# A change to a kernel

A Trainium2 kernel in raw Bass. Each change is traced through the code before it is run; then its result is given, and at the end why.

## The inputs

From the reference program:

~~~python
D_MODEL = 1024
BATCH = 1
SEQ = 512
DEPTH = 2
GRID_W = 64
CTX_LEN = 256
N_AB = (DEPTH + 1) // 2
N_C = DEPTH // 2
A_HEADS = 8
A_KV_HEADS = 2
A_HEAD_DIM = 64
A_WIDTH = A_HEADS * A_HEAD_DIM
A_KV_WIDTH = A_KV_HEADS * A_HEAD_DIM
WINDOW = 128
Q_BLOCK = WINDOW
ROPE_BASE = 10000.0
B_WIDTH = D_MODEL // 2
CONV_W = 3
AB_IN_WIDTH = 2 * A_WIDTH + 2 * A_KV_WIDTH + 4 * B_WIDTH
AB_OUT_WIDTH = A_WIDTH + B_WIDTH
C_HEADS = 8
C_KEY_DIM = 128
C_VAL_DIM = D_MODEL // C_HEADS
C_F_WIDTH = C_HEADS * C_KEY_DIM
C_I_WIDTH = C_HEADS * C_VAL_DIM
C_IN_WIDTH = 3 * C_F_WIDTH + 2 * C_I_WIDTH
CHUNK = 32
DEEPNORM_ALPHA = (2 * DEPTH) ** 0.25
DEEPNORM_BETA = (8 * DEPTH) ** -0.25
LN_EPS = 1e-5
RMS_EPS = 1e-6
N_EVEN = (DEPTH + 1) // 2
N_ODD = DEPTH // 2
HEAD_DIM = 64
ATT_HEADS = D_MODEL // (2 * HEAD_DIM)
ATT_WIDTH = ATT_HEADS * HEAD_DIM
ROPE_DIM = HEAD_DIM // 4
ROPE_THETA = 500000.0
DILATED_BRANCHES = ((128, 1), (512, 4), (2048, 16))
ATT_BLOCK = 128
NEG_INF = -1e30
def setup_inputs(seed=0):
    out = dict(first_inputs(seed))
    for name, value in second_inputs(seed + 1).items():
        if name != "x":
            out[name + "_2"] = value
    return out
def setup_inputs(seed=0):
    import zlib
    import numpy as np
    out = dict(_drawn_inputs(seed))
    spreads = {}
    factors = {'ctx': 3.771,
     'sink_ab': 64.0,
     'gnorm_c': 6.724,
     's5_a_re_2': 200.0,
     'rg_conv_b_2': 3.287,
     'rg_b_r_2': 62.602,
     'rg_b_i_2': 26.327,
     's5_a_im_2': 30.32,
     's5_log_dt_2': 36.08,
     's5_b_re_2': 42.248,
     's5_b_im_2': 40.176,
     's5_c_re_2': 41.632,
     's5_c_im_2': 40.872}
    for name, (base, spread) in spreads.items():
        noise = np.random.default_rng([zlib.crc32(name.encode()), seed]).standard_normal(out[name].shape)
        drawn = base * np.exp(spread * noise) if base else spread * noise
        out[name] = __import__('jax').numpy.asarray(drawn.astype(out[name].dtype))
    for name, factor in factors.items():
        out[name] = (out[name] * factor).astype(out[name].dtype)
    return out
~~~

## The kernel

This version passes the check below. Parts that the changes do not touch are left out, as marked.

~~~python
from contextlib import ExitStack
import numpy as np
import concourse.bass as bass
from concourse import mybir
F32 = mybir.dt.float32
U32 = mybir.dt.uint32
I32 = mybir.dt.int32
ALU = mybir.AluOpType
ACT = mybir.ActivationFunctionType
AX = mybir.AxisListType
P = 128
D = 1024
KD = D // P
L = 512
LC = 256
TL = L // P
TC = LC // P
LT = L + LC
HEADS = 8
DH = 64
AW = HEADS * DH
# ... lines 22 to 27 left out
WC = 256
WSLOTS = 3
HH = 2
# ... lines 31 to 37 left out
    at, out = 0, {}
# ... lines 39 to 100 left out
def program(nc, a, out, stop=99):
    lay, tw = table_layout()
    ctx = ExitStack()
    with ctx:
        sems = {}
        def sem(name):
            if name not in sems:
                sems[name] = ctx.enter_context(nc.semaphore(name))
            return sems[name]
# ... lines 110 to 116 left out
        def view(at, *dims, name="part"):
            made_views[0] += 1
            t = nc.alloc_sbuf_tensor_at(f"{name}{made_views[0]}", [P, *dims], F32, offset=base + 4 * at)
            return t[(slice(None),) * (1 + len(dims))]
        TAB = view(take_words(tw), tw, name="tables")
        def tab(name, lo=0, hi=None):
# ... lines 123 to 127 left out
        SM = view(take_words(512), 512, name="small")
# ... lines 129 to 132 left out
        x_at = take_words(6 * D)
        X = view(x_at, 6, D, name="resid")
        ht_at = take_words(KD * LT)
        HT = view(ht_at, KD, LT, name="acts")
        wr_at = take_words(WSLOTS * KD * WC)
        WR = view(wr_at, WSLOTS, KD, WC, name="weights_raw")
# ... lines 139 to 143 left out
        filled = sem("psum_filled")
# ... lines 145 to 188 left out
        def c_slots(st):
# ... lines 190 to 200 left out
            at = [sum(share[:i]) for i in range(9)]
            return [halves[at[i]:at[i + 1]] for i in range(8)]
        EQK = view(w, 8, L, name="e_qk")
        EY = view(w + 16384, KD, L, name="e_y")
        EV = view(w + 4096, TL, AW, name="e_v")
        EU = view(w + 6144, 4, L, name="e_u")
        EPB = view(w + 8192, 2, L, name="e_probs")
        EPT = view(w + 9216, 2, L, name="e_probs_t")
        EOT = view(w + 10240, 2, AW, name="e_o")
        EROT = view(w + 8192, 2, L, name="e_rot")
        EPOS = view(w + 8192, L, name="e_pos")
        A1, A2 = view(w + 9216, L, name="e_arg"), view(w + 9728, L, name="e_arg")
        COSP, SINP = tab("cos_ax"), tab("sin_ax")
        s5 = w + 11264
        CH, PAIRS, SC_ = 4, 16, 32
        S5_STEPS = 4
        U_TOK = view(w + 6144, PAIRS, CH, SC_, name="s_u")
        U_T = view(bc_at, PAIRS, P, name="s_ut")
        SHR = [view(w + 6144 + 512 * i, 4, P, name="s_hr") for i in range(2)]
        SHI = [view(w + 7168 + 512 * i, 4, P, name="s_hi") for i in range(2)]
        SBR, SBI = view(gt_at, 4, P, name="s_br"), view(gt_at + 512, 4, P, name="s_bi")
# ... lines 222 to 243 left out
        C_DIAG, N_DIAG = view(w + 19456, TL, P, name="c_diag"), view(w + 20512, TL, P, name="n_diag")
# ... lines 245 to 252 left out
        W_HI = parts("weights_hi", hi_at, 2, KD, WC)
        W_LO = [parts(f"weights_lo{i}", wr_at + i * KD * WC, KD, WC) for i in range(WSLOTS)]
        H_HI, H_LO = parts("ab_in_hi", x_at, KD, LT), parts("ab_in_lo", ht_at, KD, LT)
# ... lines 256 to 259 left out
        OWN_HI = {"y10.0": Y1_HI[0], "y10.1": Y1_HI[1], "y11.0": Y1_HI[2], "y11.1": Y1_HI[1]}
        E_HI, E_LO = parts("e_out_hi", w + 11264, KD, L), parts("e_out_lo", w + 16384, KD, L)
        EW_HI = parts("e_weights_hi", ht_at + 4096, KD, WC)
# ... lines 263 to 273 left out
        splits = []
# ... lines 275 to 284 left out
        made = {"a": 0, "v": 0, "lo": 0}
        hi_of = {"a": (sem("w_hi_act"), []), "v": (sem("w_hi_dve"), [])}
        split_chunks = []
        split_no = {}
# ... lines 289 to 301 left out
            def link(self, ins):
                ins.then_inc(self.sem, 1)
                self.n += 1
                self.eng.wait_ge(self.sem, self.n)
        def read_of(label):
            _, e, k = units[label]
            return emptied[e], k
# ... lines 309 to 314 left out
        def fill_of(label):
            return own_fill.get(label, (filled, units[label][0] + 1))
# ... lines 317 to 330 left out
        V_C, V_CC, V_BADA, V_CONV, V_NPRE, V_NFFN = 0, 8, 16, 64, 76, 92
# ... lines 332 to 363 left out
        for unit in Y_UNITS[:-3]:
# ... lines 365 to 377 left out
        for u, unit in enumerate(a_woven):
# ... lines 379 to 393 left out
        def att_events(n, fill=()):
            for j in range(0, n + 2, 2):
# ... lines 396 to 404 left out
                for i in (j, j + 1) if j < n else ():
# ... lines 406 to 409 left out
                        yield "turn", j + 1
                    if i > j and i in fill:
# ... lines 412 to 421 stand in the diff
            c, l = [TL, TL + 1], list(range(TL))
            return c + l if d == 0 else c[::-1] + l[::-1]
# ... lines 424 to 426 left out
        def _(pe):
            def take(label, engine):
                n = len(order)
                if n >= 3:
                    e, k = units[order[n - 3]][1:]
                    pe.wait_ge(emptied[e], k)
                by_engine[engine] += 1
                units[label] = (n, engine, by_engine[engine])
                order.append(label)
                return ring[n % 3]
# ... lines 437 to 443 left out
            def used_with_unit():
                released.append((filled, len(order)))
            def used_now(last):
                last.then_inc(wused, 1)
                released.append((wused, 1 + sum(x is wused for x, _ in released)))
            def gemm_f(name, wt, c0, n, ctx_on, eng, lat_on=True, pieces=None, lhs=None, rhs=HT):
                wv = chunk(pieces or cols(wt, c0, n))
                lhs = lhs or (lambda wv, k, m: wv[:, k, m * P:(m + 1) * P])
                mts = n // P
                if lat_on:
                    ps = take(name + ".lat", eng)
                    for m in range(mts):
                        for k in range(KD):
                            last = pe.matmul(ps[:, m * L:(m + 1) * L], lhs(wv, k, m), rhs[:, k, 0:L],
                                             start=k == 0, stop=k == KD - 1)
                    last.then_inc(filled, 1)
                if ctx_on:
                    ps = take(name + ".ctx", eng)
                    for m in range(mts):
                        for k in range(KD):
                            last = pe.matmul(ps[:, m * LC:(m + 1) * LC], lhs(wv, k, m), rhs[:, k, L:LT],
# ... lines 465 to 471 stand in the diff
                split_chunks.append(n)
                w_hi, w_lo = OWN_HI[name] if name in OWN_HI else W_HI[:, len(splits) % 2], W_LO[n % WSLOTS]
                if name == "em1.0":
                    w_hi = EW_HI
                hi_done, hi_list = hi_of[by]
# ... lines 477 to 483 stand in the diff
                    last.then_inc(filled, 1)
                else:
                    tile_no[name, c, t] = 1 + len(tile_no)
                    last.then_inc(sem("tile_done"), 1)
            def out_wide(name, wt, yh, yl, tiles_ready=None, rows_ready=None, before=None, c0=0):
                for c in range(c0, 2):
                    pair = []
                    for ci in range(2):
                        rows = wt[ci * 512:(ci + 1) * 512, c * 512:(c + 1) * 512].rearrange("(k p) n -> p k n", p=P)
                        hi, lo = (wide(v) for v in split_chunk(f"{name}{c}.{ci}", [(None, 4, rows)], KD))
                        by_rows = rows_ready and c == 0
                        for t, ks in ([(t, (k,)) for k in range(4) for t in range(TL)] if by_rows else
# ... lines 496 to 498 left out
                            if by_rows and t == 0:
                                if before and 4 * ci + ks[0] == before[0]:
                                    before[1]()
                                pe.wait_ge(*rows_ready(4 * ci + ks[0]))
                            if tiles_ready and c == 0 and ci == 0:
                                pe.wait_ge(tiles_ready, t + 1)
                            o, ts = pair[t // 2][:, t % 2 * 512:(t % 2 + 1) * 512], slice(t * P, (t + 1) * P)
# ... lines 506 to 521 left out
            def turns_and_first(n, name, pieces, eng, tiles_made):
                for t in range(3):
                    norm_turn(n, t, N_DIAG)
                hi, lo = split_chunk(name, pieces, by="v")
                ps = take(name + ".lat", eng)
                for t0, ms in ((0, (0,)), (0, (1,)), (2, (0, 1))):
                    ts = slice(t0 * P, (t0 + 2) * P)
# ... lines 529 to 550 left out
            def split_f(name, pieces, eng, ctx_on, xh, xl, by="a", ready=None):
                hi, lo = split_chunk(name, pieces, by=by)
                for part, t0, n in ((".lat", 0, L), (".ctx", L, LC))[:2 if ctx_on else 1]:
                    ps = take(name + part, eng)
                    for m in range(2):
                        ms, o = slice(m * P, (m + 1) * P), ps[:, m * n:(m + 1) * n]
                        for k in range(KD):
                            if ready and m == 0:
                                pe.wait_ge(ready, (KD if t0 else 0) + k + 1)
                            pe.matmul(o, hi[:, k, ms], xh[:, k, t0:t0 + n], start=k == 0, stop=False)
                            pe.matmul(o, hi[:, k, ms], xl[:, k, t0:t0 + n], start=False, stop=False)
                            last = pe.matmul(o, lo[:, k, ms], xh[:, k, t0:t0 + n], start=False, stop=k == KD - 1)
                    last.then_inc(filled, 1)
                used_with_unit()
            def gemm_t(name, wt, c0, tiles, eng, act=HT, kts=(KD,)):
                groups = [g for g in (range(0, 4), range(4, 6)) if g.start < tiles]
                if len(kts) > 1:
                    ps = take(name + ".t0", eng)
                    k0 = 0
                    for ci, kt in enumerate(kts):
                        wv = chunk(cols(wt, c0, WC, k0, kt), kt)
# ... lines 572 to 583 left out
                wv = chunk(cols(wt, c0))
# ... lines 585 to 599 left out
            def mod_rows(l, j):
                mod_no[l, j] = len(chunks)
                wv = chunk(cols(a["w_ada"][l], j * WC))
# ... lines 603 to 631 left out
            def attention(kind, q_of, k_of, v_of, PB, PT, fill=None):
                n = NT_ATT[kind] * HEADS
                for what, i in att_events(n, FILLS[kind]):
                    qt, place = divmod(i, HEADS)
                    h = HEAD[kind][place]
                    if what == "fill":
# ... lines 638 to 643 stand in the diff
                            for ps, hd in both:
                                last = pe.matmul(ps[:, b * P:(b + 1) * P], q_of(hd, qt), k_of(hd, c0), start=True, stop=True)
                                if b == len(blocks) - 1:
                                    last.then_inc(filled, 1)
                    elif what == "scores":
                        pass
                    elif what == "turn":
# ... lines 651 to 680 left out
            def head_columns(at, c):
                return [(m * P + g * DH, DH, wab[:, at + (4 * g + 2 * c + m) * DH:at + (4 * g + 2 * c + m + 1) * DH]
                         .rearrange("(k p) n -> p k n", p=P)) for m in range(2) for g in range(2)]
            def head_rows(c):
# ... lines 685 to 693 stand in the diff
            mod_next(1)
            pe.wait_ge(sem("tables_in"), 32)
            pe.wait_ge(*read_of("kv.ctx"))
            for c, tl in enumerate(([(AQ, 0), (AQ, 1)], [(AQ, 2), (AQ, 3)], [(AKV, 0)])):
                ps = take(f"rope{c}", "v")
                for j, (src, i) in enumerate(tl):
# ... lines 700 to 716 left out
            def y_product(o, t, hi, lo):
                ts = slice(t * P, (t + 1) * P)
# ... lines 719 to 728 left out
                    pe.wait_ge(sem("y_lo"), t + 1)
# ... lines 730 to 732 left out
            def between(unit):
# ... lines 734 to 748 left out
                hi, lo = parts_of[nm, c]
                t0, n = ((0, L), (L, LC))[x]
                ps = take(f"{nm}{c}.{x}{m}", "v")
                ms = slice(m * P, (m + 1) * P)
# ... lines 753 to 769 left out
                        pe.wait_ge(sem("y_lo"), t + 1)
# ... lines 771 to 942 left out
            we = a["ev_w_in_2"][0]
# ... lines 944 to 967 left out
                pe.wait_ge(sem("s5_h"), st + 1)
# ... lines 969 to 983 left out
            for c in range(2):
                wv = chunk(cols(we, 3 * AW + c * WC))
# ... lines 986 to 1000 left out
            def e_rope(c):
                pe.wait_ge(*read_of(f"eqk{c}.lat"))
                ps = take(f"erope{c}", "v")
                for j in range(2):
                    last = pe.matmul(ps[:, j * L:(j + 1) * L], tab("rot_pt"), EQK[:, 2 * c + j, :], start=True, stop=True)
# ... lines 1006 to 1012 stand in the diff
                    for u in range(2):
                        s5_kernel(u)
# ... lines 1015 to 1023 stand in the diff
                    if c == 0:
                        e_weights["glu"] = wide(chunk([(None, 4, a["s5_w_glu_2"][0].rearrange("(k p) n -> p k n", p=P))], 4))
                    e_weights["ev", c] = chunk(cols(we, 2 * AW + c * WC))
                ps = take(f"ev{c}.{t}", "a")
                for k in range(KD):
                    last = pe.matmul(ps[:, 0:WC], HT[:, k, t * P:(t + 1) * P], e_weights["ev", c][:, k, :],
# ... lines 1030 to 1033 left out
            def glu_unit(m):
# ... lines 1035 to 1041 left out
                if m == 3:
                    used_with_unit()
            def yt_units():
                pe.wait_ge(*read_of("s5y3"))
                for u in range(2):
                    ps = take(f"yt{u}", "v")
                    for i in range(2):
                        for t in range(CH):
# ... lines 1050 to 1063 stand in the diff
                    for ci in range(2):
                        rows = a["ev_w_out_2"][0][ci * 512:(ci + 1) * 512, 0:512].rearrange("(k p) n -> p k n", p=P)
# ... lines 1066 to 1076 stand in the diff
                    values_unit(*unit[1:])
                elif unit[0] == "s5y":
                    s5_output(3)
                elif unit[0] == "yt":
                    yt_units()
                elif unit[0] == "glu":
# ... lines 1083 to 1089 stand in the diff
            for t in range(E_WOVEN, TL):
                em_unit(t)
            out_wide("em", a["ev_w_out_2"][0], E_HI, lambda y, ts: E_LO[:, y, ts], c0=1)
            if stop <= 3:
                return
            def ffn(l, n):
                for what, half, c in ffn_steps():
# ... lines 1097 to 1107 left out
                    for ci, kt in enumerate(DOWN[half]):
                        src = a["ffn_w_down_2"][l]
                        rows = src[(2 * c0 + f0) * P:(2 * c0 + f0 + kt) * P, c * 512:(c + 1) * 512].rearrange("(k p) n -> p k n", p=P)
                        hi, lo = (wide(v) for v in split_chunk(f"fm{l}{half}{c}.{ci}", [(None, kt, rows)], 2 * kt, "v"))
                        if c == 0:
                            pe.wait_ge(sem("f_hi"), l * (KF // 2) + c0 + (f0 + kt + 1) // 2)
                            pe.wait_ge(sem("f_lo"), l * (KF // 2) + c0 + (f0 + kt + 1) // 2)
                        for t in range(TL):
                            o = pair[t // 2][:, t % 2 * 512:(t % 2 + 1) * 512]
                            ts = slice(t * P, (t + 1) * P)
# ... lines 1118 to 1137 left out
            for nm, wt in (("r", a["rg_w_r_2"][0]), ("i", a["rg_w_i_2"][0])):
                wv = chunk([(0, WC, wt.rearrange("h (k p) j -> p (h k) j", p=P))])
# ... lines 1140 to 1161 left out
            sp.dma_start(X[:, TL:6, :], a["ctx"][0].rearrange("(t p) n -> p t n", p=P)).then_inc(sem("x_in"), 16)
# ... lines 1163 to 1175 left out
        def _(act):
# ... lines 1177 to 1240 left out
                act.activation(H_HI[:, i % KD, t0:t1], HT[:, i % KD, t0:t1], ACT.Copy).then_inc(sem("h_hi"), 1)
# ... lines 1242 to 1319 left out
                    act.dma_start(X[:, TL:6, :], a["ctx"][0].rearrange("(t p) n -> p t n", p=P)).then_inc(sem("ctx_again"), 16)
# ... lines 1321 to 1505 left out
            act.activation(pr(7), pr(7), ACT.Sin).then_inc(sem("s5_sc"), 1)
# ... lines 1507 to 1509 left out
            def square_part(i, c, t, src, junk):
                act.activation(junk[:, t % junk.shape[1], c * 512:(c + 1) * 512], src, ACT.Square, scale=INV_SQRT_D, accum_out=SUMS(t, c)).then_inc(sem("part_squares"), 1)
# ... lines 1512 to 1515 left out
            def square_x(n, t, junk):
                act.wait_ge(sem(f"x{n + 1}_ready"), t + 1)
                act.activation(junk[:, t % junk.shape[1], :], X[:, t, :], ACT.Square, scale=INV_SQRT_D, accum_out=X_SUM(t)).then_inc(sem("x_squares"), 1)
                act.wait_ge(sem("x_squares"), 4 * (n - 1) + t + 1)
                act.activation(PRE_INV(t), X_SUM(t), ACT.Sqrt, bias=EPS_RMS).then_inc(sem("x_roots"), 1)
            def squares(part, n, junk):
                for t in range(TL + 1):
                    if t < TL:
                        part(t)
                    if t and n:
                        square_x(n, t - 1, junk)
# ... lines 1527 to 1533 stand in the diff
                square_x(1, t, C_JUNK)
            act.wait_ge(sem("x2_ready"), 4)
            act.dma_start(EPOS.bitcast(I32), a["positions_2"][0].partition_broadcast(P)).then_inc(sem("pos_in"), 16)
            def s5_weights(k):
                act.wait_ge(*fill_of(f"sw{k}1"))
                act.activation(SWT[k][:, 8:16, :], bank(f"sw{k}1")[:, :].rearrange("p (j c) -> p j c", j=8),
                               ACT.Copy).then_inc(emptied["a"], 1)
            def s5_gelu(st):
                act.wait_ge(*fill_of(f"s5y{st}"))
                act.activation(SYG[:, :, P * st:P * (st + 1)].rearrange("p t (j c) -> p j t c", j=4),
                               bank(f"s5y{st}")[:, 0:512].rearrange("p (j t c) -> p j t c", j=4, t=CH),
                               ACT.Gelu_apprx_tanh).then_inc(emptied["a"], 1)
            for c in range(2):
                act.wait_ge(*fill_of(f"eu{c}"))
                act.activation(U_TOK[:, 8 * c:8 * c + 8, :, :].rearrange("p j s c -> p s j c"),
                               bank(f"eu{c}")[:, :].rearrange("p (s j c) -> p s j c", s=CH, j=8), ACT.Copy).then_inc(emptied["a"], 1)
            for k in range(2):
                s5_weights(k)
# ... lines 1552 to 1564 stand in the diff
                    _, c, t = unit
                    act.wait_ge(*fill_of(f"ev{c}.{t}"))
                    act.activation(EV[:, t, c * WC:(c + 1) * WC], bank(f"ev{c}.{t}")[:, 0:WC], ACT.Copy).then_inc(emptied["a"], 1)
                elif unit[0] == "s5y":
                    s5_gelu(3)
                    bcast_row(BC[:, 0, :], a["norm_mix_post_2"][0]).then_inc(sem("bc_in"), 16)
                    bcast_row(BC[:, 1, :], a["norm_ffn_post_2"][0]).then_inc(sem("bc_in"), 16)
                elif unit[0] == "glu":
                    m = unit[1]
                    act.wait_ge(*fill_of(f"glu{m}"))
# ... lines 1575 to 1597 stand in the diff
            squares(lambda t: out_squares(0, "em", 1, t, E_JUNK), 2, E_JUNK)
            if stop <= 3:
                return
            def x_hi_parts(index):
                for t in range(TL):
                    ts = slice(t * P, (t + 1) * P)
                    act.wait_ge(*read_of(f"n{index + 2}.{t}"))
                    act.activation(X_HI[:, :, ts], NT[:, :, ts], ACT.Copy).then_inc(sem("x_hi"), 1)
            def ffn(l, n):
                x_hi_parts(2 * l)
                for step, (what, half, c) in enumerate(ffn_steps()):
                    if what == "pair":
                        q = l * (KF // 2) + c
                        act.wait_ge(*fill_of(f"fg{l}.{c}.lat"))
# ... lines 1612 to 1615 left out
                        act.wait_ge(*read_of(f"fu{l}.{c}.lat"))
                        act.activation(F_HI[c - HALVES[half][0]][:, :, :], FSG[:, q % 2], ACT.Copy).then_inc(sem("f_hi"), 1)
                    else:
                        if half == 0:
                            for g in range(2):
                                act.wait_ge(*fill_of(f"fm{l}0{c}.{g}"))
                                act.activation(FX[:, 2 * g:2 * g + 2, c * 512:(c + 1) * 512],
                                               bank(f"fm{l}0{c}.{g}")[:, :].rearrange("p (t c) -> p t c", t=2), ACT.Copy).then_inc(emptied["a"], 1)
# ... lines 1624 to 1686 left out
        def _(dve):
# ... lines 1688 to 1721 left out
                dve.wait_ge(sem("bc_in"), bc_count)
# ... lines 1723 to 1760 left out
            def rope(label, x, n, cb, sb_, tmp, name, count):
                dve.wait_ge(*fill_of(label))
                ps = bank(label)
                ins = dve.tensor_tensor(tmp[:, 0:n, :], ps[:, 0:n * L].rearrange("p (m t) -> p m t", m=n), sb_(n), ALU.mult)
                ins.then_inc(emptied["v"], 1)
                dve.wait_ge(*read_of(label))
                link(dve.tensor_tensor(x, x, cb(n), ALU.mult))
                dve.tensor_tensor(x, x, tmp[:, 0:n, :], ALU.add).then_inc(sem(name), 1)
                dve.wait_ge(sem(name), count)
# ... lines 1770 to 2040 left out
            MS = SM[:, 160:192].rearrange("p (t h) -> p t h", t=TL)
# ... lines 2042 to 2100 left out
            def sine_args(ang, s_, c_, tmp, ready):
                link(dve.tensor_scalar(tmp, ang, 1.0 / TWO_PI, MAGIC, ALU.mult, ALU.add))
                link(dve.tensor_scalar(tmp, tmp, -MAGIC, None, ALU.add))
                link(dve.scalar_tensor_tensor(out=s_, in0=tmp, scalar=-C1, in1=ang, op0=ALU.mult, op1=ALU.add))
                link(dve.scalar_tensor_tensor(out=s_, in0=tmp, scalar=-C2, in1=s_, op0=ALU.mult, op1=ALU.add))
                link(dve.scalar_tensor_tensor(out=s_, in0=tmp, scalar=-C3, in1=s_, op0=ALU.mult, op1=ALU.add))
                link(dve.tensor_scalar(c_, s_, np.pi / 2, None, ALU.add))
                link(dve.tensor_scalar(tmp, c_, np.pi, TWO_PI, ALU.is_gt, ALU.mult))
                link(dve.tensor_tensor(c_, c_, tmp, ALU.subtract))
                link(dve.tensor_scalar(c_, c_, PI_, -PI_, ALU.min, ALU.max))
                dve.tensor_scalar(s_, s_, PI_, -PI_, ALU.min, ALU.max).then_inc(sem(ready), 1)
# ... lines 2112 to 2172 left out
            def y1_norm(t):
# ... lines 2174 to 2190 left out
            def tile_norms(made, n, diag, dst, v0):
                for t in range(TL):
                    made(t)
                    if n and t:
                        scaled_diag(n, t - 1, diag)
                if n:
                    normed(n, 0, dst, v0)
                    normed(n, 1, dst, v0)
                    scaled_diag(n, TL - 1, diag)
                    normed(n, 2, dst, v0)
                    normed(n, 3, dst, v0)
# ... lines 2202 to 2209 left out
            def out_weighted(i, name, c, t, G):
# ... lines 2211 to 2214 left out
                if (name, c) == ("em", 0):
                    ins.then_inc(emptied["v"], 1)
                    dve.wait_ge(*read_of(f"em0.{t}"))
# ... lines 2218 to 2220 left out
            def mixer_norm(i, name, count, G, ahead, n, v0):
                dve.wait_ge(sem("bc_in"), count)
# ... lines 2223 to 2226 left out
                def made(t):
                    out_weighted(i, name, 1, t, G)
                    updated(i, t, G)
                tile_norms(made, n, N_DIAG, NT, v0)
# ... lines 2231 to 2240 stand in the diff
                dve.wait_ge(*fill_of("s5c"))
                ps = bank("s5c")
# ... lines 2243 to 2246 left out
            def s5_readout():
                dve.wait_ge(sem("s5_h"), 1)
# ... lines 2249 to 2261 left out
            def s5_skips():
                for s in range(CH):
                    q = slice(32 * s, 32 * s + 32)
                    last = dve.tensor_tensor(SDG[q], IDENT[q, q].unsqueeze(1).to_broadcast([32, PAIRS, SC_]),
                                             SD[q].unsqueeze(2).to_broadcast([32, PAIRS, SC_]), ALU.mult)
                    for k in range(KD if s else 0):
                        dve.memset(HT[q, k, L:LT].rearrange("p (h n) -> p h n", h=2)[:, :, 0:32 * s], 0.0)
                link(last)
# ... lines 2270 to 2284 left out
            def s5_step(st):
                b, n = st % 2, P - 1
                er, ei = SCOS[:, 4 * st:4 * st + 4, :], SSIN[:, 4 * st:4 * st + 4, :]
                br, bi, hr, hi = SBR, SBI, SHR[b], SHI[b]
# ... lines 2289 to 2291 left out
                    dve.wait_ge(sem("s5_h"), st)
# ... lines 2293 to 2313 left out
                cr, ci, hr, hi = er[:, :, 0:n], ei[:, :, 0:n], hr[:, :, 1:P], hi[:, :, 1:P]
# ... lines 2315 to 2319 left out
                dve.tensor_tensor(hi, hi, SP2[:, :, 0:n], ALU.add).then_inc(sem("s5_h"), 1)
            def s5_powers():
# ... lines 2322 to 2325 left out
                for s in range(CH - 2, -1, -1):
# ... lines 2327 to 2331 left out
                    dve.tensor_tensor(re1, re1, SDG, ALU.subtract)
# ... lines 2333 to 2335 left out
                    re, im = re1, im1
                last.then_inc(sem("s5_bp"), 1)
# ... lines 2338 to 2368 stand in the diff
                    dve.tensor_scalar(EY[:, 4 + 2 * u:6 + 2 * u, :].rearrange("p i (m t) -> p i t m", t=CH),
                                      bank(f"yt{u}")[:, :].rearrange("p (i t m) -> p i t m", i=2, t=CH), 0.5, None,
                                      ALU.mult).then_inc(emptied["v"], 1)
            def gate_s5(ms):
                dve.wait_ge(*read_of("glu3"))
                for m in ms:
# ... lines 2375 to 2378 left out
            def e_woven(unit):
                if unit[0] == "yt":
                    yt_units()
                elif unit == ("ev", 0, 2):
                    gate_s5((0, 1))
                elif unit == ("ev", 1, 2):
                    gate_s5((2, 3))
                elif unit[0] == "em":
# ... lines 2387 to 2393 stand in the diff
                    made["v"] += 1
                    slot, kt, w_hi, loaded, count_, by, done, _ = splits[i]
                    if by == "a":
                        continue
                    dve.wait_ge(loaded, count_)
                    dve.wait_ge(*released[split_chunks[i - 2]])
                    dve.tensor_copy(w_hi[:, 0:kt, :], WR[:, slot, 0:kt, :]).then_inc(done, 1)
# ... lines 2401 to 2403 left out
            def ffn(l, i, count):
# ... lines 2405 to 2409 left out
                at = 0
                for what, half, c in ffn_steps():
                    at += 2 if what == "pair" else 3
                    if what == "pair":
# ... lines 2414 to 2416 left out
                        dve.wait_ge(*fill_of(f"fu{l}.{c}.lat"))
                        dve.wait_ge(*read_of(f"fg{l}.{c}.lat"))
                        dve.tensor_tensor(g, g, bank(f"fu{l}.{c}.lat")[:, :].rearrange("p (m t) -> p m t", m=2), ALU.mult).then_inc(emptied["v"], 1)
# ... lines 2420 to 2427 left out
                        dve.wait_ge(sem("bc_in"), count)
# ... lines 2429 to 2448 left out
                    def made(t):
# ... lines 2450 to 2507 left out
            for t in range(8):
                if t % 2 == 0:
                    dve.wait_ge(*read_of(f"rz{t // 2}.lat"))
# ... lines 2511 to 2516 left out
        def _(pool):
            def level_args(g):
# ... lines 2519 to 2527 left out
                pool.tensor_tensor(w4[:, :, :, 0, :], ref, p4[:, :, :, 0, :], ALU.subtract)
                pool.tensor_tensor(w4[:, :, :, 1, :], p4[:, :, :, 1, :], ref, ALU.subtract).then_inc(sem("hg_warg"), 1)
# ... lines 2530 to 2539 stand in the diff
                pool.wait_ge(sem("h_hi"), i + 1)
                pool.tensor_tensor(H_LO[:, i % KD, t0:t1], HT[:, i % KD, t0:t1], H_HI[:, i % KD, t0:t1], ALU.subtract).then_inc(sem("h_lo"), 1)
            lo_upto("bg1")
            for qt in range(6):
                ts = slice(qt * P, (qt + 1) * P)
# ... lines 2545 to 2549 left out
                pool.tensor_tensor(Y_LO[:, :, ts], AY[:, :, ts], Y_HI[:, :, ts], ALU.subtract).then_inc(sem("y_lo"), 1)
# ... lines 2551 to 2581 left out
            def s5_tables():
                link = pool_link
                def doubled(js, k):
                    n = 1 << k
                    lo, hi = slice(0, n), slice(n, 2 * n)
# ... lines 2587 to 2604 left out
            def x_lo_parts(index):
                for t in range(TL):
                    ts = slice(t * P, (t + 1) * P)
                    pool.wait_ge(sem("x_hi"), TL * index + t + 1)
                    pool.tensor_tensor(X_LO[:, :, ts], NT[:, :, ts], X_HI[:, :, ts], ALU.subtract).then_inc(sem("x_lo"), 1)
            def ffn(l):
# ... lines 2611 to 2617 left out
                at = 0
                for what, half, c in ffn_steps():
                    at += 2 if what == "pair" else 3
                    lo_upto(names[at])
                    if what == "pair":
# ... lines 2623 to 2625 left out
                        pool.tensor_tensor(F_LO[i][:, :, :], FSG[:, q % 2], F_HI[i][:, :, :], ALU.subtract).then_inc(sem("f_lo"), 1)
                    lo_upto(names[at + 1])
            def own_lo(name, dst, src, hi, n, cut, n0=0):
# ... lines 2629 to 2646 stand in the diff
            if stop >= 5:
                lo_upto("rx0")
                x_lo_parts(1)
                lo_upto("rz3")
                own_lo("rg_out", R_LO, RM, R_HI, 4, lambda v, t: v[:, t, :])
                lo_upto("om0.0")
# ... lines 2653 to 2663 left out
            if last <= 2:
                pool.wait_ge(sem("bc_in"), 64)
# ... lines 2666 to 2680 left out
~~~

## The check

Each version is built for the chip and then run in the instruction-level simulator with its race detector on. The run must end, and the outputs must be finite and agree with the reference within bounds. A version can fail by a data race, a semaphore race, a deadlock, NaN or inf, wrong values, a read of memory that it has not written, or a refusal by the build. The simulator fills memory that was never written with NaN and refuses most reads of bytes that still belong to an earlier tile.

## Change 1, to the kernel above

~~~diff
--- before.py
+++ after.py
@@ -412,10 +412,16 @@
                         yield "fill", i
         HEAD = {"A": (0, 4, 1, 5, 2, 6, 3, 7), "E": tuple(range(HEADS))}
         NT_ATT = {"A": TL + TC, "E": TL}
+        EQ_ORDER = (0, 2, 1, 3)
+        LO_BY_V = ("em0.0", "em0.1", "em1.0")
         E_FILL = {0: ("ev", 0, 0), 1: ("s5y",), 2: ("ev", 1, 0), 3: ("yt",), 4: ("glu", 0), 6: ("glu", 1), 8: ("ev", 0, 1),
                   10: ("ev", 1, 1), 12: ("glu", 2), 14: ("glu", 3), 16: ("ev", 0, 2), 18: ("ev", 1, 2), 20: ("ev", 0, 3),
                   22: ("ev", 1, 3), 26: ("em", 0), 28: ("em", 1), 30: ("em", 2)}
         E_FILL = {i: [unit] for i, unit in E_FILL.items()}
+        E_FILL[0].append(("rope",))
+        for i, parts_lo in {20: [("w_lo", "em0.0")], 22: [("y_lo", 0)], 24: [("w_lo", "em0.1")], 26: [("y_lo", 1)],
+                            28: [("y_lo", 2), ("y_lo", 3)], 30: [("w_lo", "em1.0")]}.items():
+            E_FILL[i] = parts_lo + E_FILL.get(i, [])
         E_WOVEN = 3
         FILLS = {"A": AB_FILL, "E": E_FILL}
         def hg_seq(d):
@@ -465,7 +471,7 @@
                                              start=k == 0, stop=k == KD - 1)
                     last.then_inc(filled, 1)
                 used_with_unit()
-            def split_chunk(name, pieces, kt=KD, by="a"):
+            def split_chunk(name, pieces, kt=KD, by="a", wait_lo=True):
                 chunk(pieces, kt)
                 n = len(chunks) - 1
                 split_no[name] = len(splits)
@@ -477,7 +483,13 @@
                 hi_list.append(name)
                 splits.append((n % WSLOTS, kt, w_hi, wload[n % WSLOTS], wcount[n % WSLOTS], by, hi_done, len(hi_list)))
                 pe.wait_ge(hi_done, len(hi_list))
-                pe.wait_ge(sem("w_lo"), len(splits))
+                if not wait_lo:
+                    return w_hi, w_lo
+                by_v = sum(x in split_no for x in LO_BY_V)
+                if name in LO_BY_V:
+                    pe.wait_ge(sem("w_lo_v"), by_v)
+                else:
+                    pe.wait_ge(sem("w_lo"), len(splits) - by_v)
                 return w_hi, w_lo
             def tile_end(last, name, c, t):
                 if t % 2:
@@ -638,6 +650,8 @@
                         for unit in FILLS[kind][i]:
                             fill(unit)
                     elif what == "scores" and i % 2 == 0:
+                        if kind == "E" and i in (0, 4):
+                            pe.wait_ge(sem("eroped"), 2 + i // 2)
                         blocks = att_blocks(kind, qt)
                         both = [(take(f"{kind}s{i + x}", "a"), HEAD[kind][place + x]) for x in range(2)]
                         for b, (c0, _, mask) in enumerate(blocks):
@@ -685,9 +699,29 @@
                 wt = a["w_out_ab"][0][:, c * WC:(c + 1) * WC]
                 return [("rows", (64 * g, 64 * g + 64, 0, 4), wt[256 * g:256 * g + 256, :].rearrange("(k p) n -> p k n", p=DH)) for g in range(2)] + \
                     [("rows", (0, P, 4, KD), wt[AW:D, :].rearrange("(k p) n -> p k n", p=P))]
-            for c in range(2):
-                split_f(f"q{c}", head_columns(0, c),
-                        "a", True, H_HI, H_LO, "a", None if c else sem("h_lo"))
+            hi, lo = split_chunk("q0", head_columns(0, 0), wait_lo=False)
+            ps = take("q0.lat", "a")
+            for n, (wv, act_parts, made_) in enumerate(((hi, H_HI, "h_hi"), (hi, H_LO, "h_lo"), (lo, H_HI, "h_hi"))):
+                if n == 2:
+                    pe.wait_ge(sem("w_lo"), len(splits))
+                for k in range(KD):
+                    pe.wait_ge(sem(made_), k + 1)
+                    for m in range(2):
+                        last = pe.matmul(ps[:, m * L:(m + 1) * L], wv[:, k, m * P:(m + 1) * P], act_parts[:, k, 0:L],
+                                         start=n == 0 and k == 0, stop=n == 2 and k == KD - 1)
+            last.then_inc(filled, 1)
+            ps = take("q0.ctx", "a")
+            for m in range(2):
+                ms, o = slice(m * P, (m + 1) * P), ps[:, m * LC:(m + 1) * LC]
+                for k in range(KD):
+                    if m == 0:
+                        pe.wait_ge(sem("h_lo"), KD + k + 1)
+                    pe.matmul(o, hi[:, k, ms], H_HI[:, k, L:LT], start=k == 0, stop=False)
+                    pe.matmul(o, hi[:, k, ms], H_LO[:, k, L:LT], start=False, stop=False)
+                    last = pe.matmul(o, lo[:, k, ms], H_HI[:, k, L:LT], start=False, stop=k == KD - 1)
+            last.then_inc(filled, 1)
+            used_with_unit()
+            split_f("q1", head_columns(0, 1), "a", True, H_HI, H_LO)
             split_f("kv", cols(wab, 512), "a", True, H_HI, H_LO)
             mod_next(0)
             split_f("ga0", head_columns(768, 0), "a", True, H_HI, H_LO)
@@ -1006,7 +1040,7 @@
                 last.then_inc(filled, 1)
             for st in range(S5_STEPS):
                 s5_input(st)
-                gemm_f(f"eqk{st}", we, st * WC, WC, False, "a")
+                gemm_f(f"eqk{EQ_ORDER[st]}", we, EQ_ORDER[st] * WC, WC, False, "a")
                 if st == 1:
                     pe.wait_ge(sem("s5_rep"), 2)
                     pe.wait_ge(sem("s5_cp"), 1)
@@ -1015,9 +1049,8 @@
                 if st > 1:
                     s5_output(st - 2)
                 if st:
-                    e_rope(st - 1)
+                    e_rope(EQ_ORDER[st - 1])
             s5_output(2)
-            e_rope(3)
             e_weights, em_parts = {}, []
             def values_unit(c, t):
                 if t == 0:
@@ -1050,14 +1083,14 @@
                             last = pe.transpose(ps[:, (CH * i + t) * P:(CH * i + t + 1) * P],
                                                 SYG[:, t, (2 * u + i) * P:(2 * u + i + 1) * P], IDENT)
                     last.then_inc(filled, 1)
-            def em_half(o, t, ci):
+            def em_half(o, t, ci, order_=(0, 1)):
                 hi, lo = em_parts[ci]
                 ts = slice(t * P, (t + 1) * P)
                 for k in range(4):
                     y = 4 * ci + k
-                    pe.matmul(o, E_HI[:, y, ts], hi[:, k, :], start=y == 0, stop=False)
+                    pe.matmul(o, E_HI[:, y, ts], hi[:, k, :], start=ci == order_[0] and k == 0, stop=False)
                     pe.matmul(o, E_HI[:, y, ts], lo[:, k, :], start=False, stop=False)
-                    last = pe.matmul(o, E_LO[:, y, ts], hi[:, k, :], start=False, stop=y == KD - 1)
+                    last = pe.matmul(o, E_LO[:, y, ts], hi[:, k, :], start=False, stop=ci == order_[1] and k == 3)
                 return last
             def em_unit(t):
                 if t == 0:
@@ -1066,11 +1099,14 @@
                         em_parts.append([wide(v) for v in split_chunk(f"em0.{ci}", [(None, 4, rows)], KD)])
                 ps = take(f"em0.{t}", "v")
                 pe.wait_ge(sem("ey_lo"), t + 1)
-                last = em_half(ps[:, 0:512], t, 0)
-                if t == TL - 1:
-                    used_now(last)
-                em_half(ps[:, 0:512], t, 1).then_inc(filled, 1)
-                if t == TL - 1:
+                if t < TL - 1:
+                    em_half(ps[:, 0:512], t, 0)
+                    em_half(ps[:, 0:512], t, 1).then_inc(filled, 1)
+                    return
+                em_half(ps[:, 0:512], t, 1, (1, 0))
+                pe.wait_ge(sem("ey_lo"), t + 2)
+                em_half(ps[:, 0:512], t, 0, (1, 0)).then_inc(filled, 1)
+                for ci in range(2):
                     used_with_unit()
             def e_between(unit):
                 if unit[0] == "ev":
@@ -1083,7 +1119,8 @@
                     glu_unit(unit[1])
                 elif unit[0] == "em":
                     em_unit(unit[1])
-            pe.wait_ge(sem("eroped"), 4)
+                elif unit[0] == "rope":
+                    e_rope(EQ_ORDER[3])
             attention("E", lambda h, qt: EQK[64 * (h % 2):64 * (h % 2) + 64, h // 2, qt * P:(qt + 1) * P],
                       lambda h, c0: EQK[64 * (h % 2):64 * (h % 2) + 64, 4 + h // 2, c0:c0 + P],
                       lambda h, vt: EV[:, vt, h * DH:(h + 1) * DH], EPB, EPT, e_between)
@@ -1527,7 +1564,7 @@
             def out_squares(i, name, c, t, junk):
                 act.wait_ge(*tile_done(name, c, t))
                 square_part(i, c, t, tile_bank(name, c, t), junk)
-            C_JUNK, E_JUNK, F_JUNK = (view(at, n, D, name="junk") for at, n in ((w + 17408, 1), (w + 15360, 1), (x_at + 4 * D, TL)))
+            C_JUNK, E_JUNK, F_JUNK = (view(at, n, D, name="junk") for at, n in ((w, 1), (w + 15360, 1), (x_at + 4 * D, TL)))
             for t in range(TL):
                 act.wait_ge(sem("y_var"), t + 1)
                 act.activation(SM[:, 96 + t:97 + t], SM[:, 105 + 2 * t:106 + 2 * t], ACT.Sqrt, bias=EPS_LN).then_inc(sem("y_root"), 1)
@@ -1552,13 +1589,16 @@
             for k in range(2):
                 act.activation(SBR4[k][:, :, :, :], SBB[k].unsqueeze(2).to_broadcast([P, PAIRS, CH, SC_]),
                                ACT.Copy).then_inc(sem("s5_rep"), 1)
-            act.wait_ge(sem("rope_arg"), 1)
-            link(act.activation(COSP, COSP, ACT.Sin))
-            act.activation(SINP, SINP, ACT.Sin).then_inc(sem("rope_tab"), 1)
-            for c in range(4):
+            for st, c in enumerate(EQ_ORDER):
+                if st == 1:
+                    act.wait_ge(*fill_of("sk1"))
                 pair(f"eqk{c}.lat", EQK, c, 0)
-                if c > 1:
-                    s5_gelu(c - 2)
+                if st == 0:
+                    act.wait_ge(sem("rope_arg"), 1)
+                    link(act.activation(COSP, COSP, ACT.Sin))
+                    act.activation(SINP, SINP, ACT.Sin).then_inc(sem("rope_tab"), 1)
+                if st > 1:
+                    s5_gelu(st - 2)
             s5_gelu(2)
             def e_woven(unit):
                 if unit[0] == "ev":
@@ -1575,23 +1615,26 @@
                     act.activation(EU[:, m, :], bank(f"glu{m}")[:, 0:L], ACT.Tanh).then_inc(emptied["a"], 1)
                 elif unit[0] == "em":
                     out_squares(0, "em", 0, unit[1], E_JUNK)
-            def y_hi_e(t):
+            def y_hi_e(t, ys=slice(0, KD)):
                 ts = slice(t * P, (t + 1) * P)
                 if t == 0:
                     act.wait_ge(sem("s5_out"), 4)
-                act.wait_ge(sem("E_normed"), t + 1)
-                act.activation(E_HI[:, :, ts], EY[:, :, ts], ACT.Copy).then_inc(sem("ey_hi"), 1)
+                if ys.start == 0:
+                    act.wait_ge(sem("E_normed"), t + 1)
+                act.activation(E_HI[:, ys, ts], EY[:, ys, ts], ACT.Copy).then_inc(sem("ey_hi"), 1)
             def e_ahead(i):
                 if i == 18:
                     hi_upto("em0.0")
-                elif i == 23:
+                elif i == 24:
                     hi_upto("em0.1")
-                elif i == 29:
+                elif i == 30:
                     hi_upto("em1.0")
-                elif i in (20, 22, 27):
-                    y_hi_e((20, 22, 27).index(i))
+                elif i in (20, 22, 26):
+                    y_hi_e((20, 22, 26).index(i))
+                elif i == 28:
+                    y_hi_e(3, slice(4, KD))
             attention("E", EPB, EPT, 0.125, False, e_ahead, e_woven)
-            y_hi_e(3)
+            y_hi_e(3, slice(0, 4))
             for t in range(E_WOVEN, TL):
                 out_squares(0, "em", 0, t, E_JUNK)
             hi_upto("em1.1")
@@ -2231,10 +2274,10 @@
             for t in range(TL):
                 last = y1_join(0, t)
             link(last)
+            dve.wait_ge(sem("bc_in"), 64)
+            tile_norms(y1_norm, 1, C_DIAG, HT, V_NPRE)
             s5_weights()
             s5_inputs()
-            dve.wait_ge(sem("bc_in"), 64)
-            tile_norms(y1_norm, 1, C_DIAG, HT, V_NPRE)
             if stop <= 2:
                 return
             def s5_turned_c():
@@ -2338,31 +2381,32 @@
                 dve.wait_ge(sem("s5_bp"), 1)
             s5_turned_c()
             s5_powers()
-            dve.wait_ge(sem("pos_in"), 16)
-            link(dve.tensor_copy(A1, EPOS.bitcast(I32)))
-            link(dve.tensor_scalar(A1, A1, colt(0), None, ALU.mult))
-            sine_args(A1, SINP, COSP, A2, "rope_arg")
-            dve.wait_ge(sem("rope_arg"), 1)
-            s5_skips()
             for k in range(2):
                 s5_turned(f"sw{k}0", SWT[k][:, 0:8, :])
             for u in range(2):
                 s5_turned(f"su2{u}", U_T[:, 8 * u:8 * u + 8, :])
             cosb = lambda n: COSP.unsqueeze(1).to_broadcast([P, n, L])
             sinb = lambda n: SINP.unsqueeze(1).to_broadcast([P, n, L])
+            def e_rope(n):
+                c = EQ_ORDER[n]
+                rope(f"erope{c}", EQK[:, 2 * c:2 * c + 2, :], 2, cosb, sinb, EROT, "eroped", n + 1)
             for st in range(S5_STEPS):
                 s5_step(st)
                 if st == 0:
+                    dve.wait_ge(sem("s5_h"), 1)
+                    dve.wait_ge(sem("pos_in"), 16)
+                    link(dve.tensor_copy(A1, EPOS.bitcast(I32)))
+                    link(dve.tensor_scalar(A1, A1, colt(0), None, ALU.mult))
+                    sine_args(A1, SINP, COSP, A2, "rope_arg")
+                    dve.wait_ge(sem("rope_arg"), 1)
                     s5_readout()
+                    s5_skips()
                     dve.wait_ge(sem("rope_tab"), 1)
                 if st == 1:
                     for u in range(2):
                         s5_kernel(u)
                 if st:
-                    c = st - 1
-                    rope(f"erope{c}", EQK[:, 2 * c:2 * c + 2, :], 2, cosb, sinb, EROT, "eroped", c + 1)
-            c = S5_STEPS - 1
-            rope(f"erope{c}", EQK[:, 2 * c:2 * c + 2, :], 2, cosb, sinb, EROT, "eroped", c + 1)
+                    e_rope(st - 1)
             def yt_units():
                 for u in range(2):
                     dve.wait_ge(*fill_of(f"yt{u}"))
@@ -2387,7 +2431,20 @@
                     if unit[1] == 0:
                         dve.wait_ge(sem("bc_in"), 96)
                     out_weighted(0, "em", 0, unit[1], EG)
+                elif unit[0] == "rope":
+                    e_rope(3)
+                elif unit[0] == "w_lo":
+                    slot, kt, w_hi, _, _, _, done, count_ = splits[split_no[unit[1]]]
+                    dve.wait_ge(done, count_)
+                    dve.tensor_tensor(W_LO[slot][:, 0:kt, :], WR[:, slot, 0:kt, :], w_hi[:, 0:kt, :], ALU.subtract).then_inc(sem("w_lo_v"), 1)
+                elif unit[0] == "y_lo":
+                    y_lo_e(unit[1], unit[1], slice(4 if unit[1] == TL - 1 else 0, KD))
+            def y_lo_e(n, t, ys):
+                ts = slice(t * P, (t + 1) * P)
+                dve.wait_ge(sem("ey_hi"), n + 1)
+                dve.tensor_tensor(E_LO[:, ys, ts], EY[:, ys, ts], E_HI[:, ys, ts], ALU.subtract).then_inc(sem("ey_lo"), 1)
             attention("E", EPB, EPT, 0.125, False, finish_e, e_woven)
+            y_lo_e(TL, TL - 1, slice(0, 4))
             def hi_upto(name):
                 while made["v"] <= split_no[name]:
                     i = made["v"]
@@ -2530,10 +2587,12 @@
             def lo_upto(name):
                 while made["lo"] <= split_no[name]:
                     i = made["lo"]
+                    made["lo"] += 1
+                    if i in [split_no[x] for x in LO_BY_V if x in split_no]:
+                        continue
                     slot, kt, w_hi = splits[i][:3]
                     pool.wait_ge(*splits[i][6:8])
                     pool.tensor_tensor(W_LO[slot][:, 0:kt, :], WR[:, slot, 0:kt, :], w_hi[:, 0:kt, :], ALU.subtract).then_inc(sem("w_lo"), 1)
-                    made["lo"] += 1
             lo_upto("q0")
             for i in range(2 * KD):
                 t0, t1 = ((0, L), (L, LT))[i // KD]
@@ -2629,18 +2688,11 @@
                 for i in range(n0, n):
                     pool.wait_ge(sem(f"{name}_hi"), i + 1)
                     pool.tensor_tensor(cut(dst, i), cut(src, i), cut(hi, i), ALU.subtract).then_inc(sem(f"{name}_lo"), 1)
-            tile = lambda v, t: v[:, :, t * P:(t + 1) * P]
             if stop >= 2:
                 lo_upto("y11.1")
                 s5_powers()
                 s5_tables()
             if stop >= 3:
-                lo_upto("em0.0")
-                own_lo("ey", E_LO, EY, E_HI, 2, tile)
-                lo_upto("em0.1")
-                own_lo("ey", E_LO, EY, E_HI, 3, tile, 2)
-                lo_upto("em1.0")
-                own_lo("ey", E_LO, EY, E_HI, 4, tile, 3)
                 lo_upto("em1.1")
             if stop >= 4:
                 ffn(0)
~~~

### Trace

1. The diff, in order.
- Tables: `EQ_ORDER`, `LO_BY_V`. `E_FILL[0]` gains `("rope",)`; keys 20 to 30 gain `w_lo`/`y_lo` units.
- `split_chunk`: `wait_lo`, and a new semaphore `w_lo_v`.
- PE attention: `eroped` waits at i = 0 and 4.
- q0 is unrolled with three passes over `H_HI`/`H_LO`; q1 goes through `split_f` without `ready`.
- PE E stage: eqk order 0,2,1,3; rope 3 moves into fill 0; `em_half` gets an order; `em_unit(3)` runs ci 1, then ci 0. `eroped >= 4` is removed.
- ACT: `C_JUNK` moves from w+17408 to w; the sine, gelu and eqk order changes; a wait on sk1 is added; `y_hi_e` is split for tile 3; `e_ahead` indices move.
- DVE: the norms move before `s5_weights`; position angles move after step 0; rope order changes; `w_lo`, `y_lo` and rope fills are added.
- Pool: `lo_upto` skips three names; the `ey` low parts are removed.

2. Low-part counts. `split_no[name]` is set before `by_v` is formed, so em0.0 gives `by_v`=1, em0.1 gives 2 and em1.0 gives 3. DVE increments `w_lo_v` in fills 20, 24 and 30, in that order. Pool skips those three and PE subtracts them: `len(splits) - by_v`. `made["lo"] += 1` now precedes `continue`, so the Pool loop ends. The counts agree.

3. The q0 block. Each m covers 512 fp32 columns, one bank. `start=n == 0 and k == 0` is the first matmul in each bank, and n=2, k=7 is the last. Pass 0 waits `h_hi` 1..8, pass 1 `h_lo` 1..8, pass 2 `w_lo`. Pool runs `lo_upto("q0")` before the activation low parts, so no cycle forms. The ctx part waits `h_lo` 9..16, and each of those follows its `h_hi`. Its two m groups share a bank but run one after the other, so the second start clears only bits of a finished group. q1 needs no waits after that. Closed.

4. `ey` counts. ACT increments `ey_hi` for tiles 0, 1, 2, 3 upper, 3 lower: 1..5. DVE waits n+1 = 1, 2, 3, 4, then `TL`+1 = 5. PE waits `ey_lo` t+1 for t<3. For t=3 it waits 4, runs ci=1 (y 4..7), waits 5, then runs ci=0. Start is at ci=1, k=0 and stop at ci=0, k=3. The upper half needs only `s5_out`, waited at t=0. Both em0 chunks are then released with the unit's fill. These close.

5. Head coverage of the new `eroped` waits. Rope n=0 is c=0 (EQK 0,1: queries of heads 0..3). n=1 is c=2 (EQK 4,5: keys of heads 0..3). Scores 0..3 use heads 0..3 and wait 2+0 = 2. i=4 uses head 4 and waits 2+2 = 4. DVE gives counts 1..4 in that order. The EQK reads are covered.

6. The removed `eroped >= 4` also kept attention from starting before the ropes had ended. What else relied on it? `EROT = view(w + 8192, 2, L)` spans words w+8192 to w+9216. `EPB = view(w + 8192, 2, L)` spans exactly the same words, both slots. `rope` writes `tmp[:, 0:n, :]` with n=2, all 1024 words, and reads them again in its last add. Before the change that add preceded `eroped` 4, hence every score and every write of `EPB`. Now rope n=2 and rope n=3 come after `eroped` 2, the only rope count that scores 0 awaits.

7. Rope n=3 in numbers. It is a fill at index 0, issued by PE after scores 0 and 1. Ring order, if no turn comes between, is s5y2, Es0, Es1, ev0.0, erope3. `take("erope3")` waits for unit n-3, which is Es0, emptied by "a". Es0 is emptied when ACT has read the scores; its probabilities go to `EPB`, the buffer passed to ACT's `attention`. DVE then writes both rows of `EROT` over them. Es1's probabilities go to the other row; nothing printed orders that write with the rope. If a turn unit comes first, unit n-3 becomes Es1 and both rows are filled before the rope writes.

8. Could the transposes of probabilities 0 and 1 both be finished before fill 0? The event generator is partly left out. The printed end has `yield "turn", j + 1` followed by `if i > j and i in fill`, so fill j+1 follows that turn, while fill j is issued somewhere apart. The exact place of fill 0 is not printed. With fill 0 before turn 0 or between turns 0 and 1, a row holding live probabilities is overwritten. Only with both turns before it would the rows be dead, and then scores 2 and 3 would also have to be kept back from `EPB`.

9. Rope n=2 (c=1). `emptied["v"]` is incremented by the first instruction, after which `x, x, cb` and the add reading `tmp` still run. Es1's take has erope1 at n-3 (erope1, s5y2, Es0, Es1), so the PE can issue scores once `tmp` is written but before it is read. ACT's write of `EPB` then meets the add, unless it awaits a DVE maximum in the left-out attention body. DVE order would close this one, since `rope` ends with its own wait. It would not protect rope n=3. If the maximum of head 0 came after fill 0, erope3 would wait on Es0 for ever instead; that placement is not shown.

10. The remaining places. `C_JUNK` at w is 1024 words, under `EQK[:, 0:2]`. ACT writes EQK only later on its own queue; the earlier tenants of w are left out. The `sk1` wait before ACT empties eqk2: taking sk1 needs the unit three before it, which is step 1's input if s5_input and s5_kernel each take one unit, consumed by DVE. Under that count there is no cycle. A1/A2 at w+9216..10240 lie under `EPT`, but `rope_arg` and `rope_tab` finish before the first rope. ACT's sine follows `pair` of eqk0, and DVE waits `rope_tab` after it; PE does not stand in between. Norms before `s5_weights` leave `link` counts consistent, as they are numbered by build order; the bodies of `s5_weights` and `s5_inputs` are left out.

11. Weighing. Semaphore counts, q0, head coverage and the tile-3 split close. The one that does not is the scratch of the late ropes: DVE's `EROT` writes and reads share every byte with ACT's and PE's `EPB`, and the wait that separated them was removed. The printed ring waits even place rope 3 after probabilities have been written. The race detector is expected to report this first. A cycle through a maximum is a smaller possibility, and a pass requires an event order that the printed lines do not show.

Verdict before the run: it fails with a data race (chance of passing: 24 in 100).

### Result

The version failed with a data race.

~~~text
RaceCondition: Single-core race (core 0)
WRITE(e_rot56_104) without proper synchronization with prior op READ(e_probs53_101) which is PE instruction #4644, but this WRITE is only synchronized with PE instructions through #4642.
Prior Instruction I-5720 :  PE Matmult wait:S[act_emptied]>=177 out=[dt.float32@ring0_set:[[1024, 128], [1, 128]]] in=[dt.float32@tables1_49_set:[[4488, 128], [1, 128]], dt.float32@e_probs53_101_set+512:[[1024, 128], [1, 128]]] start_tensor_calc=True stop_tensor_calc=True is_transpose=True tile_size=(128, 128) tile_position=(0, 0)  update:S[psum_filled]++1
Current Instruction I-15295 : DVE TensorTensor wait:S[psum_filled]>=368 out=[dt.float32@e_rot56_104_set:[[1024, 128], [1, 1024]]] in=[dt.float32@ring1_set:[[1024, 128], [1, 1024]], dt.float32@tables1_49_set+3458:[[4488, 128], [0, 2], [1, 512]]] op=AluOpType.mult  update:S[dve_emptied]++1
~~~

## Trying a fix

Steps 6 to 8 found it: rope 3's DVE write of `e_rot` meets the PE transpose #4644 reading `e_probs`, row 1, beyond #4642. Rope 3 needs other scratch: `SHR[0]` and `SHI[0]`, last read by `s5_output(2)`. For step 9, scores 0 should await rope 2.

~~~diff
--- before.py
+++ after.py
@@ -209,4 +209,5 @@
         EOT = view(w + 10240, 2, AW, name="e_o")
         EROT = view(w + 8192, 2, L, name="e_rot")
+        EROT_LAST = view(w + 6144, 2, 2, L, name="e_rot_last")[:, :, 0, :]
         EPOS = view(w + 8192, L, name="e_pos")
         A1, A2 = view(w + 9216, L, name="e_arg"), view(w + 9728, L, name="e_arg")
@@ -652,5 +653,5 @@
                     elif what == "scores" and i % 2 == 0:
                         if kind == "E" and i in (0, 4):
-                            pe.wait_ge(sem("eroped"), 2 + i // 2)
+                            pe.wait_ge(sem("eroped"), 3 + i // 4)
                         blocks = att_blocks(kind, qt)
                         both = [(take(f"{kind}s{i + x}", "a"), HEAD[kind][place + x]) for x in range(2)]
@@ -2390,5 +2391,5 @@
             def e_rope(n):
                 c = EQ_ORDER[n]
-                rope(f"erope{c}", EQK[:, 2 * c:2 * c + 2, :], 2, cosb, sinb, EROT, "eroped", n + 1)
+                rope(f"erope{c}", EQK[:, 2 * c:2 * c + 2, :], 2, cosb, sinb, EROT if n < 3 else EROT_LAST, "eroped", n + 1)
             for st in range(S5_STEPS):
                 s5_step(st)
~~~

`EROT_LAST` takes rows w+6144 and w+7168, clear of `EPB` and of `SHR[1]`/`SHI[1]`, which `s5_output(3)` still reads. `s5_output(2)` precedes erope3 on PE. `EU` is written from glu 0 on, likely behind DVE's yt units. The wait for 3 depends on nothing in attention. Left-out tenants of these rows, or a later fault now uncovered, are the remaining risk; a pass is likelier. Chance of passing: 76 in 100.

The patched version passed the check.

The run confirms that the patched version passes; it was not run on a chip. Moving rope 3's scratch cures the fault and keeps that rope in fill 0. That `s5_output(2)` reads `SHR[0]` and `SHI[0]` last, and that `EU` is first written after rope 3, rests on left-out lines. The wait for 3 gives up the overlap of scores 0 with rope 2. It had no run of its own, so its need is not proven.

## Why change 1 failed

A write must be ordered before or after another engine's reads of the same bytes, whichever names the views carry. Before the change, `pe.wait_ge(sem("eroped"), 4)` put every rope's writes first: attention began only after all four ropes had ended. The engines are unsynchronized without semaphores, by the Trainium skill's overview, so a chip could transpose rope products in place of probabilities (not run).

The trace in hindsight. The trace's forecast was right. Steps 6 and 7 decided it and hold: equal spans, the lost wait for 4, and rope 3 following scores 0 and 1 in the ring. Step 8 left the place of fill 0 open; the result settles that a transpose of row 1 follows the fill. The rope's multiply was reached, so step 9's endless wait on Es0 is not seen. Its overlap of rope 2's add with ACT's write was not reported; the patched version orders scores 0 after rope 2 all the same.

To carry over. When a wait that gated a whole phase is lowered or removed, compare the byte spans of all work that may now overlap the phase, its scratch included, with the phase's buffers, not only the results the wait was named for.
